# A change to a kernel

A Trainium2 kernel in raw Bass. Each change is traced through the code before it is run; then its result is given, and at the end why.

## The inputs

From the reference program:

~~~python
D_MODEL = 1024
BATCH = 1
SEQ = 512
DEPTH = 1
CHUNK = 64
Q_BLOCK = 128
ROPE_THETA = 10000.0
NORM_EPS = 1e-6
DA_HEADS = 8
DA_HEAD_DIM = 64
DA_V_DIM = 2 * DA_HEAD_DIM
DA_QK_WIDTH = DA_HEADS * 2 * DA_HEAD_DIM
DA_V_WIDTH = DA_HEADS * DA_V_DIM
ML_HEADS = 4
ML_INNER = 2 * D_MODEL
ML_HEAD_DIM = ML_INNER // ML_HEADS
ML_CONV = 4
ML_QKV_BLOCK = 4
MEM_LEN = 256
CA_HEADS = 4
CA_HEAD_DIM = D_MODEL // CA_HEADS
CA_WIDTH = CA_HEADS * CA_HEAD_DIM
N_BRANCH = 3
IN_SIZES = (DA_QK_WIDTH, DA_QK_WIDTH, DA_V_WIDTH, ML_INNER, ML_INNER, CA_WIDTH, N_BRANCH * D_MODEL)
IN_WIDTH = DA_QK_WIDTH * 2 + DA_V_WIDTH + ML_INNER * 2 + CA_WIDTH + N_BRANCH * D_MODEL
N_EXPERTS = 32
TOP_K = 4
D_FF = D_MODEL
SWIGLU_LIMIT = 7.0
SWIGLU_ALPHA = 1.702
kernel_name = 'hybrid_diffattn_mlstm_memxattn_moe_block'
~~~

The reference program's inputs, by name, type and shape:

~~~text
x: float32 [1, 512, 1024]
mem: float32 [1, 256, 1024]
attn_norm_g: float32 [1, 1024]
w_in: float32 [1, 1024, 11264]
b_gate: float32 [1, 3072]
da_q_norm_g: float32 [1, 64]
da_k_norm_g: float32 [1, 64]
da_lambda_q1: float32 [1, 64]
da_lambda_k1: float32 [1, 64]
da_lambda_q2: float32 [1, 64]
da_lambda_k2: float32 [1, 64]
da_subln_g: float32 [1, 128]
ml_conv_w: float32 [1, 4, 2048]
ml_conv_b: float32 [1, 2048]
ml_wq: float32 [1, 512, 4, 4]
ml_wk: float32 [1, 512, 4, 4]
ml_wv: float32 [1, 512, 4, 4]
ml_w_if: float32 [1, 6144, 8]
ml_b_if: float32 [1, 8]
ml_out_norm_g: float32 [1, 2048]
ml_skip: float32 [1, 2048]
mem_norm_g: float32 [1, 1024]
ca_w_kv: float32 [1, 1024, 2048]
ca_q_norm_g: float32 [1, 256]
ca_k_norm_g: float32 [1, 256]
w_branch_da: float32 [1, 1024, 1024]
w_branch_ml: float32 [1, 2048, 1024]
w_branch_ca: float32 [1, 1024, 1024]
w_out: float32 [1, 1024, 1024]
ffn_norm_g: float32 [1, 1024]
router_w: float32 [1, 1024, 32]
router_b: float32 [1, 32]
w_gate_up: float32 [1, 32, 1024, 2048]
b_gate_up: float32 [1, 32, 2048]
w_down: float32 [1, 32, 1024, 1024]
b_down: float32 [1, 32, 1024]
~~~

## The kernel

This version passes the check below. Parts that the changes do not touch are left out, as marked.

~~~python
import math
from contextlib import ExitStack
import numpy as np
import concourse.bass as bass
from concourse import mybir
F32 = mybir.dt.float32
I32 = mybir.dt.int32
R32 = mybir.dt.float32r
ALU = mybir.AluOpType
ACT = mybir.ActivationFunctionType
AX = mybir.AxisListType.X
ds = bass.ds
P = 128
D = 1024
S = 512
KT = D // P
TT = S // P
# ... lines 18 to 20 left out
DH, DV, NH = 64, 128, 8
# ... lines 22 to 26 left out
LAMBDA_INIT = 0.8 - 0.6 * math.exp(-0.3 * 0)
# ... lines 28 to 42 left out
class Chain:
    def __init__(self, eng, sem):
        self.eng, self.sem, self.n = eng, sem, 0
    def __call__(self, op):
        self.n += 1
        op.then_inc(self.sem, 1)
        self.eng.wait_ge(self.sem, self.n)
    def restart(self):
        if self.n:
            self.eng.sem_clear(self.sem)
        self.n = 0
class Core:
    def __init__(self, nc, ctx, A):
# ... lines 56 to 58 left out
        self.banks = [ctx.enter_context(nc.psum_tensor(f"bank{i}", [P, 512], F32)) for i in range(8)]
# ... lines 60 to 73 left out
    def sem(self, name):
        self.sems.append(self.nc.alloc_semaphore(name))
        return self.sems[-1]
# ... lines 77 to 88 left out
def hold(K, pool, sem, n):
    pool.wait_ge(sem, n)
    pool.sem_inc(K.held, 1)
# ... lines 92 to 94 left out
def refill(K, sp, q, i):
    sp.dma_start(K.wraw[:, i, :], K.A["w_units"][ds(q * 4 + i, 1)].rearrange("o p n -> (o p) n")).then_inc(K.s_unit[i], 16)
def unit_hi(K, act, q, i):
    act.wait_ge(K.s_unit[i], q * 16 + 16)
    K.nc.scalar.activation(K.whi[:, i, :], K.wraw[:, i, :], ACT.Copy).then_inc(K.s_whi, 1)
def unit_lo(K, dve, q, i):
    dve.wait_ge(K.s_whi, q * 4 + (i + 1))
    K.nc.vector.tensor_tensor(K.wlo[:, i, :], K.wraw[:, i, :], K.whi[:, i, :].bitcast(F32), ALU.subtract).then_inc(K.s_wlo, 1)
@staged
def stage_prep(K, ctx):
# ... lines 105 to 110 left out
    s_const, s_in, s_ss, s_rs, s_xs, s_xT, s_hi, s_lo = (
        K.sem("prep_" + n) for n in ("const", "in", "ss", "rs", "xs", "xT", "hi", "lo"))
    s_in = [s_in] + [K.sem(f"prep_in{t}") for t in range(1, TT + MT)]
    src = [(x_sb, t, A["x"], t) for t in range(TT)] + [(m_sb, t, A["mem"], t) for t in range(MT)]
    kept = [(K.xnH, K.xnL, K.banks[k][:], k, "g_attn") for k in range(KT)] + \
           [(K.memH, K.memL, K.banks[k][:, 0:M], k, "g_mem") for k in range(KT)]
    with nc.Block() as block:
        @block.sync
        def _(sp):
# ... lines 120 to 123 left out
            sp.dma_start(K.rope[:], A["rope"]).then_inc(s_const, 16)
# ... lines 125 to 168 left out
        def _(dve):
# ... lines 170 to 173 left out
            for i in range(2):
                g = K.dag[:, i, :]
                g1, g2 = g[:, 0:32].unsqueeze(1).broadcast_to([P, TT, 32]), g[:, 32:64].unsqueeze(1).broadcast_to([P, TT, 32])
                cos, sin = K.rope[:, :, 0:32], K.rope[:, :, 32:64]
# ... lines 178 to 189 left out
def stage_da(K, ctx):
    nc, A = K.nc, K.A
    sb = lambda n, s: K.sb("da_" + n, s, ctx=ctx)
# ... lines 193 to 198 left out
    qk = sb("qk", [P, TT, 256])
    sq, raw, t1, t2 = (sb(n, [P, 256]) for n in ("sq", "raw", "t1", "t2"))
    ss, rs = sb("ss", [P, TT, 4]), sb("rs", [P, TT, 4])
    E = [[sb(f"E{i}{c}", [P, S]) for c in range(2)] for i in range(2)]
    a, aT = sb("a", [P, S]), sb("aT", [P, S])
    mx, rl = sb("mx", [P, 2]), sb("rl", [P, 2])
    nm, l = ([sb(n + str(i), [P, 2]) for i in range(2)] for n in ("nm", "l"))
    osq, oss, ors, on = sb("osq", [P, P]), sb("oss", [P, TT]), sb("ors", [P, TT]), sb("on", [P, TT, P])
# ... lines 207 to 216 stand in the diff
            for par in range(2):
                body(hp * 2 + par, par, True, True)
            end()
        for par in range(2):
            body(NH - 2 + par, par, par == 0, False)
        end()
    def chunk(t, i):
        return t[:, 2 * i:2 * i + 2, :].rearrange("p k n -> p (k n)")
    with nc.Block() as block:
        @block.sync
        def _(sp):
            for i in range(4):
                refill(K, sp, 0, i)
            with sp.Fori(1, NH // 2) as hp:
                for par in range(2):
# ... lines 232 to 253 stand in the diff
                    pe.wait_ge(s_exp, START + n * 8)
                for c in range(2):
                    for i in range(TT):
                        mm = nc.tensor.transpose(qkb[c][:, i * P:(i + 1) * P], qk[:, i, c * P:(c + 1) * P], K.ident[:])
                mm.then_inc(s_qkT, 1)
            def scores(h, par, i):
                if i < 2:
                    pe.wait_ge(s_qkTe, h + 1)
                    pe.wait_ge(s_kTe, h + 1)
# ... lines 263 to 267 left out
            def pv(h, par, i):
                pe.wait_ge(s_aTe, START + h * 4 + (i + 1))
                pe.wait_ge(s_on, START + h * 4 + i)
                for j in range(i + 1):
                    mm = nc.tensor.matmul(ob[:, i * P:(i + 1) * P], aT[:, j * P:(j + 1) * P], v[par][:, j, :],
                                          start=(j == 0), stop=(j == i))
                mm.then_inc(s_pv, 1)
            def body(h, par, more, more2):
# ... lines 276 to 283 stand in the diff
                    pe.wait_ge(s_aTe, START + h * 4 + i)
                    if i == 0:
                        pe.wait_ge(s_yTe, START + h)
# ... lines 287 to 306 stand in the diff
        def _(act):
            def keep_proj(n, par, i):
                act.wait_ge(s_proj, n * 4 + (i + 1))
                act.wait_ge(s_pjD, n * 4 + i)
                nc.scalar.activation(sq[:], pj[i % 2][:, 0:256], ACT.Square)
                nc.scalar.activation(raw[:], pj[i % 2][:, 0:256], ACT.Copy)
                nc.scalar.activation(v[par][:, i, :], pj[i % 2][:, 256:384], ACT.Copy).then_inc(s_pjA, 1)
            def keep_qkT(n, par):
                act.wait_ge(s_qkT, n + 1)
                nc.scalar.activation(qT[par][:], qkb[0][:], ACT.Copy).then_inc(s_qkTe, 1)
            def keep_o(h, i):
                act.wait_ge(s_pv, START + h * 4 + (i + 1))
                act.wait_ge(s_oss, START + h * 4 + i)
                if i == 0:
                    act.wait_ge(s_yT, START + h)
                nc.scalar.activation(osq[:], ob[:, i * P:(i + 1) * P], ACT.Square,
                                     accum_out=oss[:, i:i + 1]).then_inc(s_oss, 1)
                nc.scalar.activation(on[:, i, :], ob[:, i * P:(i + 1) * P], ACT.Copy).then_inc(s_on, 1)
# ... lines 325 to 329 left out
                    nc.scalar.activation(E[e][c][:, 0:n], Sb[e][c][:, 0:n], ACT.Exp, bias=nm[e][:, c:c + 1], scale=scale,
                                         accum_out=l[e][:, c:c + 1]).then_inc(s_exp, 1)
            def slab_hi(n, par, i):
                if i == 0:
                    act.wait_ge(s_w[par], 16 if isinstance(n, int) else (n - par) * 8 + 16)
                nc.scalar.activation(chunk(shi[par], i), chunk(slab[par], i), ACT.Copy).then_inc(s_wh, 1)
            def body(h, par, more, more2):
                for i in range(TT):
# ... lines 338 to 345 stand in the diff
                    if i:
                        keep_o(h, i - 1)
                    if more2:
# ... lines 349 to 361 stand in the diff
            nc.scalar.activation(K.lamv[:, 2:4], K.lamv[:, 0:2], ACT.Exp).then_inc(K.s_lam, 1)
            for i in range(TT):
                keep_proj(0, 0, i)
# ... lines 365 to 370 stand in the diff
            for used in (s_on, s_exp, s_aTe, s_yTe, s_oss, s_yT, s_a, s_pv, s_aT):
                pool.sem_inc(used, START)
            chain = Chain(pool, K.chains["pool"])
            def rotate(n, i):
                hold(K, pool, s_ss, n * 4 + (i + 1))
                chain(rstd(pool, nc, chain, rs[:, i, :], ss[:, i, :], DH, K.half[:, 0:4]))
                hold(K, pool, s_pjD, n * 4 + (i + 1))
                if i == 0:
                    hold(K, pool, s_qkT, n)
                nc.gpsimd.tensor_tensor(qk[:, i, :].rearrange("p (g d) -> p g d", g=4),
                                        t1[:].rearrange("p (g d) -> p g d", g=4),
                                        rs[:, i, :].unsqueeze(2).broadcast_to([P, 4, DH]), ALU.mult).then_inc(s_rope, 1)
            def o_rstd(h):
# ... lines 384 to 398 stand in the diff
        def _(dve):
            chain = Chain(dve, K.chains["dve"])
            def rope(n, i):
                dve.wait_ge(s_pjA, n * 4 + (i + 1))
                nc.vector.tensor_reduce(ss[:, i, :], sq[:].rearrange("p (g d) -> p g d", g=4), AX,
                                        ALU.add).then_inc(s_ss, 1)
                dve.wait_ge(s_rope, n * 4 + i)
                src = raw[:].rearrange("p (g c d) -> p g c d", g=2, c=2)
                d1 = t1[:].rearrange("p (g c d) -> p g c d", g=2, c=2)
                d2 = t2[:].rearrange("p (g c d) -> p g c d", g=2, c=2)
                C, Sn = K.ropeC[:, i, :, :], K.ropeS[:, i, :, :]
                nc.vector.tensor_tensor(d1, src, C.unsqueeze(2).broadcast_to([P, 2, 2, DH]), ALU.mult)
                nc.vector.tensor_tensor(d2[:, :, :, 0:32], src[:, :, :, 32:64],
                                        Sn[:, :, 0:32].unsqueeze(2).broadcast_to([P, 2, 2, 32]), ALU.mult)
                chain(nc.vector.tensor_tensor(d2[:, :, :, 32:64], src[:, :, :, 0:32],
                                              Sn[:, :, 32:64].unsqueeze(2).broadcast_to([P, 2, 2, 32]), ALU.mult))
                nc.vector.tensor_tensor(t1[:], t1[:], t2[:], ALU.add).then_inc(s_pjD, 1)
            def negmax(h, i, wait=True):
# ... lines 417 to 425 left out
            def keep_kT(n, par):
                dve.wait_ge(s_qkT, n + 1)
                nc.vector.tensor_copy(kT[par][:], qkb[1][:]).then_inc(s_kTe, 1)
            def slab_lo(n, par, i):
                dve.wait_ge(s_wh, n * 4 + (i + 1))
                nc.vector.tensor_tensor(slo[par][:, i * 768:(i + 1) * 768], chunk(slab[par], i),
                                        chunk(shi[par], i).bitcast(F32), ALU.subtract).then_inc(s_wl, 1)
            def body(h, par, more, more2):
                for i in range(TT):
                    n, e = (i + 1) * P, i % 2
                    if i + 1 < TT:
                        negmax(h, i + 1)
                    dve.wait_ge(s_exp, START + h * 8 + (2 * i + 2))
                    dve.wait_ge(s_a, START + h * 4 + i)
                    chain(nc.vector.reciprocal(rl[:], l[e][:]))
                    chain(nc.vector.tensor_tensor(rl[:, 1:2], rl[:, 1:2], K.lamv[:, 4:5], ALU.mult))
                    dve.wait_ge(s_aT, START + h * 4 + i)
# ... lines 443 to 454 stand in the diff
                dve.wait_ge(s_on, START + h * 4 + 4)
                nc.vector.tensor_tensor(on[:], on[:], ors[:].unsqueeze(2).broadcast_to([P, TT, P]),
                                        ALU.mult).then_inc(s_onr, 1)
                if more:
                    negmax(h + 1, 0)
                dve.wait_ge(s_yT, START + h + 1)
# ... lines 461 to 466 stand in the diff
            chain(nc.vector.tensor_tensor(K.lamv[:, 4:5], K.lamv[:, 3:4], K.lamv[:, 2:3], ALU.subtract))
            chain(nc.vector.tensor_scalar(K.lamv[:, 4:5], K.lamv[:, 4:5], -LAMBDA_INIT, None, ALU.add))
            for i in range(TT):
                rope(0, i)
# ... lines 471 to 476 stand in the diff
def stage_ca(K, ctx):
    nc, A = K.nc, K.A
    sb = lambda n, s: K.sb("ca_" + n, s, ctx=ctx)
    PAIRS = CAH // 2
    rows = [("k", 0), ("k", 1), ("q", 0), ("q", 1), ("q", 2), ("q", 3), ("v", 0), ("v", 1)]
    NR, NQK = len(rows), 6
    raw, sq = sb("raw", [P, NQK, 512]), sb("sq", [P, CAD])
    ss, rs = sb("ss", [P, NQK, 2]), sb("rs", [P, NQK, 2])
# ... lines 485 to 490 left out
    (s_use, s_row, s_rowA, s_rs, s_nrm, s_tr, s_trk, s_S, s_nm, s_exp, s_p, s_pT, s_pTk, s_y, s_yk, s_yd) = (
        K.sem("ca_" + n) for n in ("unit_used", "row", "row_kept", "rstd", "normed", "turned", "turned_kept", "scores",
                                   "negmax", "exp", "p", "pT", "pT_kept", "y", "y_kept", "y_da_stored"))
    scale = CAD ** -0.5
    KINDS = {"k": (0, 2, 0, 2), "q": (1, 4, 2, 6), "v": (2, 2, 0, 8)}
    def score_bank(n, t):
        return K.banks[1] if n and t % 2 else K.banks[6]
    def row_bank(r):
        return K.banks[r if r < NQK else r - NQK]
    with nc.Block() as block:
# ... lines 501 to 512 stand in the diff
        def _(pe):
            def part(n, what, i):
                kind, tiles, bank, _ = KINDS[what]
                q = 3 * n + kind
                if i == 0:
                    if what == "k" and n:
                        pe.wait_ge(s_rowA, NR * n)
                    if what == "q" and n:
                        pe.wait_ge(s_trk, 2 * n - 1)
                    if what == "v":
                        pe.wait_ge(s_rowA, NR * n + 2)
                pe.wait_ge(K.s_wlo, q * 4 + i + 1)
                H, L = (K.xnH, K.xnL) if what == "q" else (K.memH, K.memL)
                for t in range(tiles):
                    for j in range(2):
                        k, w, x = 2 * i + j, slice(j * 512, (j + 1) * 512), slice(t * P, (t + 1) * P)
                        out = K.banks[bank + t][:]
                        nc.tensor.matmul(out, H[:, k, x], K.whi[:, i, w], start=(k == 0), stop=False)
                        nc.tensor.matmul(out, H[:, k, x], K.wlo[:, i, w], start=False, stop=False)
                        mm = nc.tensor.matmul(out, L[:, k, x], K.whi[:, i, w], start=False, stop=(k == KT - 1))
                    if i == 3:
                        mm.then_inc(s_row, 1)
                if i < 3:
                    mm.then_inc(s_use, 1)
            def group(n, what):
                for i in range(4):
                    part(n, what, i)
# ... lines 540 to 553 left out
            def scores(n, t):
# ... lines 555 to 557 left out
                elif n == 0:
                    pe.wait_ge(s_exp, g)
                elif t == 1:
                    pe.wait_ge(s_rowA, NR * n + NR)
# ... lines 562 to 575 left out
                                             K.ident[:])
                mm.then_inc(s_pT, 1)
            def pv(n):
                pe.wait_ge(s_pTk, TT * n + TT)
                for j in range(4):
                    g = 4 * n + j
                    if j >= 2:
                        pe.wait_ge(s_yk, g - 1)
                    for m in range(MT):
# ... lines 585 to 591 stand in the diff
            group(1, "k")
            for t in range(TT):
                scores(0, t)
                part(1, "q", t)
                turn_p(0, t)
            part(1, "v", 0)
            pv(0)
            for i in range(1, 4):
                part(1, "v", i)
            turn(1)
            scores(1, 0)
            for t in range(TT):
                if t + 1 < TT:
                    scores(1, t + 1)
                turn_p(1, t)
            pv(1)
        @block.scalar
# ... lines 609 to 615 stand in the diff
                if n:
                    act.wait_ge(s_tr, 2 * n)
                act.wait_ge(s_rowA, NR * n + r)
                for j in range(2):
                    nc.scalar.activation(sq[:], row_bank(r)[:, j * CAD:(j + 1) * CAD], ACT.Square,
                                         accum_out=ss[:, r, j:j + 1]).then_inc(K.chains["act"], 1)
                    act.wait_ge(K.chains["act"], (NQK * n + r) * 2 + j + 1)
                nc.scalar.activation(raw[:, r, :], row_bank(r)[:], ACT.Copy).then_inc(s_rowA, 1)
            def keep_rows(n, what):
                _, tiles, _, last = KINDS[what]
                for r in range(last - tiles, last):
                    keep_row(n, r)
            def his(u0, u1):
                for u in range(u0, u1):
                    unit_hi(K, act, u // 4, u % 4)
            def exp(n, t):
# ... lines 632 to 634 left out
                    act.wait_ge(s_pT, g - 1)
                for j in range(2):
                    op = nc.scalar.activation(E[g % 2][:, j, :], score_bank(n, t)[:, j * M:(j + 1) * M], ACT.Exp,
                                              bias=nm[g % 2][:, j:j + 1], scale=scale, accum_out=l[g % 2][:, j:j + 1])
                op.then_inc(s_exp, 1)
            def keep_p(n, t):
                act.wait_ge(s_pT, TT * n + t + 1)
                if n:
# ... lines 643 to 651 stand in the diff
            his(15, 19)
            keep_rows(1, "k")
            his(19, 20)
            exp(0, 0)
            for t in range(TT):
                keep_p(0, t)
                if t + 1 < TT:
                    exp(0, t + 1)
                    his(20 + t, 21 + t)
            keep_rows(1, "q")
            his(23, 27)
            keep_rows(1, "v")
            exp(1, 0)
            for t in range(TT):
                if t + 1 < TT:
                    exp(1, t + 1)
                keep_p(1, t)
            act.sem_clear(K.chains["act"])
        @block.gpsimd
        def _(pool):
            chain = Chain(pool, K.chains["pool"])
            for n in range(PAIRS):
                for r in range(NQK):
                    pool.wait_ge(s_rowA, NR * n + r + 1)
                    if n:
                        pool.wait_ge(s_nrm, NQK * (n - 1) + r + 1)
                    rstd(pool, nc, chain, rs[:, r, :], ss[:, r, :], CAD, K.half[:, 0:2]).then_inc(s_rs, 1)
            chain.restart()
        @block.vector
        def _(dve):
            chain = Chain(dve, K.chains["dve"])
# ... lines 683 to 689 left out
            def los(u0, u1):
                for u in range(u0, u1):
                    unit_lo(K, dve, u // 4, u % 4)
# ... lines 693 to 702 left out
            def negmax(n, t):
# ... lines 704 to 707 left out
                nc.vector.tensor_scalar(nm[g % 2][:], mx[g % 2][:], -scale, None, ALU.mult).then_inc(s_nm, 1)
            def share(n, t):
                g = TT * n + t
                dve.wait_ge(s_exp, g + 1)
                chain(nc.vector.reciprocal(rl[g % 2][:], l[g % 2][:]))
                nc.vector.tensor_tensor(E[g % 2][:], E[g % 2][:], rl[g % 2][:].unsqueeze(2).broadcast_to([P, 2, M]),
                                        ALU.mult).then_inc(s_p, 1)
            def keep_y(n):
# ... lines 716 to 724 stand in the diff
            los(15, 19)
            negmax(0, 0)
            norm_rows(1, 0, 2)
            los(19, 20)
            share(0, 0)
            for t in range(1, TT):
                negmax(0, t)
                share(0, t)
                los(19 + t, 20 + t)
            keep_y(0)
            norm_rows(1, 2, NQK)
            los(23, 27)
            keep_turned(1)
            negmax(1, 0)
            for t in range(TT):
                if t + 1 < TT:
                    negmax(1, t + 1)
# ... lines 742 to 745 left out
def stage_ml(K, ctx):
# ... lines 747 to 751 left out
    first, second, third, fourth = K.y_daT, sb("second", [P, 2048]), sb("third", [P, 2048]), sb("fourth", [P, 2560])
# ... lines 753 to 755 left out
    bqk = first[:].rearrange("p (w g n) -> p w g n", w=2, g=NX)
    kT = first[:, 0:2048].rearrange("p (c s) -> p c s", c=CT)
    sd = first[:, 2048:4096].rearrange("p (c s) -> p c s", c=CT)
    av, Mx, em = (first[0:4, 2048 + i * S:2048 + (i + 1) * S] for i in range(3))
# ... lines 760 to 772 left out
    pj, vb, G = K.banks[0:2], K.banks[3:7], K.banks[2]
    Sb, nb = K.banks[2:4], K.banks[4:6] + K.banks[2:4]
    den, hTb, selb, colb = K.banks[6], (K.banks[7], K.banks[6]), K.banks[3:7], K.banks[7]
    (s_c, s_bqk, s_bv, s_hc, s_pad, s_pj, s_pjk, s_B, s_Bk, s_conv, s_xc, s_W2, s_v, s_vk, s_G, s_f, s_e, s_row, s_turn,
     s_negM, s_dl, s_dw, s_S, s_sdw, s_sd, s_den, s_c1, s_num, s_w1, s_pw, s_hn, s_sx, s_hT, s_u, s_y) = (
        K.sem("ml_" + n) for n in (
            "const", "blocks_qk", "blocks_v", "cols", "pad", "proj", "proj_kept", "bq", "bq_kept", "conv", "xc", "W2",
# ... lines 780 to 787 left out
    at = {what: n for n, what in enumerate(order)}
# ... lines 789 to 796 left out
    with nc.Block() as block:
        @block.sync
        def _(sp):
# ... lines 800 to 806 left out
            for u in range(QX * 4 + 4, QZ * 4 + 20):
                sp.wait_ge(s_pj, user(u - 4) + 1)
                refill(K, sp, u // 4, u % 4)
# ... lines 810 to 812 left out
        def _(pe):
            def slot(what):
                n = at[what]
                if n >= 2:
                    pe.wait_ge(s_pjk, n - 1)
                return pj[n % 2][:]
            def project(what, u):
                out = slot(what)
                pe.wait_ge(K.s_wlo, u + 1)
                i = u % 4
                for k in range(KT):
                    w = slice(k * P, (k + 1) * P)
                    nc.tensor.matmul(out, K.whi[:, i, w], K.xnH[:, k, :], start=(k == 0), stop=False)
                    nc.tensor.matmul(out, K.wlo[:, i, w], K.xnH[:, k, :], start=False, stop=False)
                    mm = nc.tensor.matmul(out, K.whi[:, i, w], K.xnL[:, k, :], start=False, stop=(k == KT - 1))
# ... lines 828 to 863 left out
            def scores(h, j):
# ... lines 865 to 870 left out
                elif j == 1 and h == 0:
                    pe.wait_ge(s_negM, MLH)
                elif j >= 2:
# ... lines 874 to 879 left out
            def rows():
                pe.wait_ge(s_row, 1)
# ... lines 882 to 905 left out
            def turn(h):
                pe.wait_ge(s_hn, h * TT + TT)
                for c in range(CT):
                    if c >= 2:
                        pe.wait_ge(s_u, h * CT + (c - 1))
                    elif h == 0:
# ... lines 912 to 916 left out
            for g in range(NX):
# ... lines 918 to 925 left out
                elif g > 5:
# ... lines 927 to 956 left out
        def _(act):
            def took(what):
                act.wait_ge(s_pj, at[what] + 1)
                return pj[at[what] % 2][:]
            def hi(u):
                unit_hi(K, act, u // 4, u % 4)
# ... lines 963 to 972 left out
            def keep_kq(h, c0, c1):
                for c in range(c0, c1):
                    if c == 0 and h:
                        act.wait_ge(s_S, h * TT)
                    elif c == 0:
# ... lines 978 to 1016 left out
            nc.scalar.activation(em, em, ACT.Exp, scale=-1.0).then_inc(s_row, 1)
# ... lines 1018 to 1065 left out
        def _(dve):
            chain = Chain(dve, K.chains["dve"])
            def lo(u):
                unit_lo(K, dve, u // 4, u % 4)
# ... lines 1070 to 1118 left out
            for h in range(MLH):
# ... lines 1120 to 1157 left out
                for c in range(CT):
# ... lines 1159 to 1161 left out
                    elif h and c < 2 and u + 2 < QZ * 4 + 18:
# ... lines 1163 to 1169 left out
def stage_mix(K, ctx):
# ... lines 1171 to 1175 left out
    whi, wlo = K.whi, K.wlo
# ... lines 1177 to 1180 left out
    s_half, s_acast, s_asplit, s_g, s_sg, s_y, s_m, s_add, s_o, s_h, s_x = (K.sem("mix_" + n) for n in (
# ... lines 1182 to 1206 left out
    G = [rt(f"spots{h}", at, 8 * P)[:].rearrange("p (k t r) -> p k t r", k=TOPK, t=2) for h, at in enumerate((4096, 0))]
# ... lines 1208 to 1211 left out
    K.combT, K.bdn = combT, bdn
# ... lines 1213 to 1223 left out
    (s_wx, s_xhi, s_xlo, s_c, s_ss, s_rs, s_hn, s_hd, s_tr, s_trk, s_lg, s_ind, s_pos, s_ex, s_exd, s_rw, s_oh, s_li,
     s_first, s_nb, s_off, s_cb, s_cbT, s_b1, s_bh, s_mhi, s_mlo) = (K.sem("rt_" + n) for n in (
         "out_units", "out_units_hi", "out_units_lo", "const", "sumsq", "rstd", "hn", "hn_stored", "hnT", "hnT_kept",
         "logits", "chosen", "places", "shifted", "exp", "told", "spots", "listed", "first", "blocks", "offsets",
# ... lines 1228 to 1233 left out
    H = [slice(2 * h, 2 * h + 2) for h in range(2)]
    wide4 = wide[:].rearrange("p (k t e) -> p k t e", k=TOPK, t=TT)
    share = K.rec[:].bitcast(F32).rearrange("p (t k f) -> p k t f", t=TT, k=TOPK)[:, :, :, 2]
    with nc.Block() as block:
        @block.sync
        def _(sp):
            def pairs(q):
                for i in range(RING):
                    sp.wait_ge(s_y if i % 2 else s_g, q * 2 + (i // 2 - 1))
                    refill(K, sp, q + Q0, i)
# ... lines 1244 to 1252 left out
            with sp.Fori(0, 2) as it:
                for u in range(12):
# ... lines 1255 to 1259 left out
                    refill(K, sp, *unit(it * 3 + (ML0 // RING + 1 + Q0), u))
# ... lines 1261 to 1276 left out
        def _(pe):
            def product(bank, q, i, hi, lo, k0, depth, ready=None):
                pe.wait_ge(K.s_wlo, q * 4 + (Q0 * 4 + i + 1))
                for k in range(KT):
                    if ready is not None:
                        pe.wait_ge(s_asplit, ready + k + 1)
                    w = slice(k * P, (k + 1) * P)
                    x = slice((k0 + k) * S, (k0 + k + 1) * S)
                    wl, xl = wlo[:, i, w], lo[:, x]
                    nc.tensor.matmul(bank[:], whi[:, i, w], hi[:, x], start=(k0 + k == 0), stop=False)
                    nc.tensor.matmul(bank[:], whi[:, i, w], xl, start=False, stop=False)
# ... lines 1288 to 1315 left out
            def out(bank, t, j, wh, wl):
                for k in range(2):
                    a = slice((2 * j + k) * S + t * P, (2 * j + k) * S + (t + 1) * P)
                    w = slice(k * 512, (k + 1) * 512)
# ... lines 1320 to 1325 left out
            def out_right(t, behind=()):
                for j in range(4):
                    if t == 0:
                        pe.wait_ge(s_xlo, j + 1)
                    w = slice(j * 1024, (j + 1) * 1024)
# ... lines 1331 to 1347 left out
            for j in range(4):
                pe.wait_ge(K.s_wlo, Q0 * 4 + OUT0 + j + 1)
                pe.wait_ge(s_asplit, MIX + 2 * j + 2)
                for t in range(TT):
                    out(ob[t], t, j, whi[:, j, :], wlo[:, j, :])
# ... lines 1353 to 1395 left out
        def _(act):
# ... lines 1397 to 1406 left out
            for kind, nxt, first in ((0, YCA, 0), (1, YML, KT // 2)):
                if kind:
                    act.wait_ge(s_y, KT)
                with act.Fori(first, first + KT // 2) as it:
                    for i in range(2):
                        unit_hi(K, act, *unit(it + Q0, 2 * i + 2))
                        unit_hi(K, act, *unit(it + Q0, 2 * i + 3))
                        tile_hi(nxt, it * 2 + (i - 2 * first))
# ... lines 1415 to 1419 left out
            with act.Fori(0, 2) as it:
                for i in range(4):
                    for n in range(3):
                        unit_hi(K, act, *unit(it * 3 + (ML0 // RING + Q0), 3 * i + 2 + n))
# ... lines 1424 to 1427 left out
            for g in range(2, 4):
                unit_hi(K, act, *unit(OUT0 // RING + Q0, g))
            act.wait_ge(s_y, 3 * KT)
            act.wait_ge(s_wx, 16)
            for u in range(4):
                w = slice(u * 1024, (u + 1) * 1024)
# ... lines 1434 to 1463 left out
        def _(pool):
            for used in (s_sg, s_m, s_add):
                pool.sem_inc(used, START)
# ... lines 1467 to 1483 left out
            nc.gpsimd.tensor_copy(K.moe_LG[:, 0:1], K.first[:, 0, 0:1]).then_inc(K.s_LG, 1)
# ... lines 1485 to 1490 left out
        def _(dve):
# ... lines 1492 to 1505 left out
            for kind, nxt, first in ((0, YCA, 0), (1, YML, KT // 2)):
                with dve.Fori(first, first + KT // 2) as it:
                    for i in range(2):
                        unit_lo(K, dve, *unit(it + Q0, 2 * i + 2))
                        unit_lo(K, dve, *unit(it + Q0, 2 * i + 3))
                        tile_lo(dve, nxt, it * 2 + (i - 2 * first))
                        combine(it * 2 + i, i, it * 2 + (i - 2 * first), kind)
            for k in range(KT, 2 * KT):
                tile_lo(dve, YML, k)
            with dve.Fori(0, 2) as it:
                for i in range(4):
                    for n in range(3):
                        unit_lo(K, dve, *unit(it * 3 + (ML0 // RING + Q0), 3 * i + 2 + n))
                    combine(it * 4 + (2 * KT + i), i % 2, it * 4 + i, 2)
                    tile_lo(dve, MIX, it * 4 + i)
            for g in range(2, 4):
                unit_lo(K, dve, *unit(OUT0 // RING + Q0, g))
            for u in range(4):
                w = slice(u * 1024, (u + 1) * 1024)
# ... lines 1525 to 1538 left out
            nc.vector.memset(K.first[:], 0)
# ... lines 1540 to 1611 left out
            into = lambda f: K.first[:, :, f]
# ... lines 1613 to 1636 left out
def stage_moe(K, ctx):
# ... lines 1638 to 1652 left out
    (s_hi, s_lo, s_use, s_LS, s_XT, s_XTh, s_XTl, s_sel, s_sg, s_cl, s_a, s_aT, s_aTh, s_aTl,
     s_ys, s_sc, s_LO, s_bd, s_h1) = (K.sem("moe_" + n) for n in (
         "unit_hi", "unit_lo", "unit_used", "list_late", "XT", "XT_hi", "XT_lo", "bias_row",
         "silu", "up_clipped", "a", "aT", "aT_hi", "aT_lo", "y", "scattered", "over_list", "bias_down", "h1"))
    CAPPED = ALPHA * LIMIT / (1.0 + math.exp(-ALPHA * LIMIT))
# ... lines 1658 to 1660 left out
    def count(n, pos):
        if isinstance(n, int) and n == 0:
            return pos + 5 if pos < 4 else pos + 1
        if isinstance(n, int) and n == NE:
            return 12 * NE + pos - 3
        return n * 12 + (pos + 1)
    def exists(n, pos):
        if isinstance(n, int) and n == 0:
            return pos not in DOWN
        if isinstance(n, int) and n == NE:
            return pos in DOWN
        return True
    def ring(n, pos):
        if isinstance(n, int) and n == 0 and pos >= 8:
# ... lines 1675 to 1679 left out
    def hi(act, n, pos):
# ... lines 1681 to 1683 left out
        if isinstance(n, int) and n == 0:
            if pos in (10, 11):
                act.wait_ge(s_use, count(0, pos - 8))
        elif isinstance(n, int) and n == 1 and pos in (2, 3):
            act.wait_ge(s_use, count(0, pos + 8))
        elif not (isinstance(n, int) and n == NE and pos >= 6):
            act.wait_ge(s_use, count(n, pos - 6) if pos >= 6 else count(n - 1, pos + 6))
# ... lines 1691 to 1697 left out
    def unit(pe, done, pos, ring, bank, xh, xl, k0, start, stop):
        pe.wait_ge(s_lo, done)
        for k in range(4):
            w = slice(k * HF, (k + 1) * HF)
            x = slice((k0 + k) * P, (k0 + k + 1) * P)
# ... lines 1703 to 1705 left out
        mm.then_inc(s_use, 1)
    def turn_x(pe, n):
        pe.wait_ge(s_Xg, n * 16 + 16)
        if not (isinstance(n, int) and n < 2):
# ... lines 1710 to 1713 left out
    def up(pe, n, par, j, places):
# ... lines 1715 to 1717 left out
        if j % 2 == 0 and not (isinstance(n, int) and n == 0):
# ... lines 1719 to 1738 left out
    def turn_a(pe, n, half):
        pe.wait_ge(s_a, n * 2 + (half + 1))
        if not (isinstance(n, int) and n == 0):
# ... lines 1742 to 1753 left out
    def keep_x_hi(act, n, par):
        act.wait_ge(s_XT, n + 1)
        if not (isinstance(n, int) and n < 2):
            act.wait_ge(s_use, n * 12 - 12)
# ... lines 1758 to 1766 left out
    def silu(act, n, half, ready):
        act.wait_ge(s_use, ready)
        if not (isinstance(n, int) and n == 0 and half == 0):
            act.wait_ge(s_a, n * 2 + half)
        nc.scalar.activation(sg[:], Hb[2 * half][:], ACT.Silu, scale=ALPHA).then_inc(s_sg, 1)
    def swiglu(dve, n, half, ready):
        dve.wait_ge(s_use, ready)
        if not (isinstance(n, int) and n == 0 and half == 0):
# ... lines 1775 to 1779 left out
        if not (isinstance(n, int) and n == 0):
# ... lines 1781 to 1783 left out
    def keep_a_hi(act, n, half, free):
        act.wait_ge(s_aT, START + n * 2 + (half + 1))
        if not (isinstance(n, int) and n == 0):
            act.wait_ge(s_use, free)
        nc.scalar.activation(aTh[:, half * HF:(half + 1) * HF], Tb[half][:], ACT.Copy,
                             scale=1.0 / ALPHA).then_inc(s_aTh, 1)
    def keep_a_lo(dve, n, half):
        dve.wait_ge(s_aTh, n * 2 + (half + 1))
        cols = slice(half * HF, (half + 1) * HF)
        nc.vector.scalar_tensor_tensor(aTl[:, cols], Tb[half][:], 1.0 / ALPHA, aTh[:, cols].bitcast(F32), ALU.mult,
                                       ALU.subtract).then_inc(s_aTl, 1)
    def weigh(act, n, j, ready):
        act.wait_ge(s_use, ready)
        if j == 0:
            act.wait_ge(s_LS, n + 1)
            if not (isinstance(n, int) and n == 0):
# ... lines 1800 to 1805 left out
    def fetch(pool, n, entries):
        if not (isinstance(n, int) and n == 0):
# ... lines 1808 to 1811 left out
    def bias_row(pool, n, par, e, free):
        if free is not None:
            hold(K, pool, s_use, free)
        nc.gpsimd.tensor_copy(sel[par][:], K.moe_pick[:, ds(e, 1)].broadcast_to([P, P])).then_inc(s_sel, 1)
    def late(pool, n, entries):
        if not (isinstance(n, int) and n == 0):
# ... lines 1818 to 1829 left out
    with nc.Block() as block:
        @block.sync
        def _(sp):
            def refill(n, first=False):
                for pos in range(12):
                    if first and pos in DOWN:
                        continue
                    sp.wait_ge(s_use, count(n, pos))
                    load(sp, n if pos in DOWN else n + 1, pos)
                    if first and pos == 1:
                        sp.wait_ge(s_h1, 2 * TT)
                        sp.dma_start(A["out"].rearrange("(t p) d -> p t d", p=P), h1).then_inc(K.s_acc, 16)
            refill(0, True)
            with sp.Fori(1, NE - 1) as n:
                refill(n)
            for pos in DOWN:
                sp.wait_ge(s_use, count(NE - 1, pos))
                load(sp, NE - 1, pos)
            def item(i, n):
                e = sp.value_load(K.over_sb[0:1, ds(i * 2, 1)], min_val=0, max_val=NE - 1)
                sp.wait_ge(s_use, i * 12 + B)
# ... lines 1851 to 1855 left out
        def _(pe):
            def turn(n, par, more):
# ... lines 1858 to 1863 left out
                if more:
# ... lines 1865 to 1890 left out
        def _(act):
# ... lines 1892 to 1896 left out
            def turn(n, par, more):
                for slot in range(12):
# ... lines 1899 to 1906 left out
                    if slot == 10:
                        silu(act, n, 1, count(n, 9))
                        if more:
# ... lines 1910 to 1935 left out
            def item(i, n):
                base = i * 12 + B
                def item_hi(q):
                    pos = ORDER[q]
                    act.wait_ge(s_w[pos], n * 16 + 16)
                    act.wait_ge(s_use, base + (q - 5 if q >= 6 else 0))
# ... lines 1942 to 1955 left out
        def _(pool):
            pool.sem_inc(s_hi, 8)
            pool.sem_inc(s_lo, 8)
            pool.sem_inc(s_use, 4)
            pool.sem_inc(s_aT, START)
            pool.sem_inc(s_aTl, START)
            listed = lambda e: K.first[:, ds(e, 1), :]
            pool.sem_inc(s_sel, 2)
            def turn(n, par, more):
                if more:
# ... lines 1966 to 2002 left out
        def _(dve):
# ... lines 2004 to 2008 left out
            def turn(n, par, more):
                for slot in range(12):
# ... lines 2011 to 2018 left out
                    if slot == 10:
                        if more:
# ... lines 2021 to 2059 left out
def program(nc, A):
    with ExitStack() as ctx:
        K = Core(nc, ctx, A)
        K.half = K.sb("half", [P, 16])
        K.ones = K.sb("ones", [P, P])
        K.lamv = K.sb("lamv", [P, 8])
        K.over_sb, K.nover = K.sb("over_sb", [1, OVER * 2], I32), K.sb("nover", [1, 1], I32)
        K.first = K.sb("first", [P, NE, 4], I32)
        K.s_lam = K.sem("lambda")
        K.held = nc.alloc_semaphore("pool_waits")
        K.lists = nc.dram_tensor("lists", [LROWS, 4], I32, kind="Internal").ap()
        K.over = nc.dram_tensor("over", [OVER, 2], I32, kind="Internal").ap()
        K.hn_d = nc.dram_tensor("hn_d", [S, D], F32, kind="Internal").ap()
        K.y_daT = K.sb("y_daT", [P, NH * S])
        K.h1 = K.y_daT[:]
        K.rec, K.orec = K.sb("rec", [P, 16 * 4], I32), K.sb("orec", [NE, 3 * 2], I32)
        K.idx, K.oidx, K.moe_LG = K.sb("idx", [P, 16], I32), K.sb("oidx", [NE, 3], I32), K.sb("moe_LG", [P, 4], I32)
        K.yda_d = nc.dram_tensor("yda_d", [P, NH * S], F32, kind="Internal").ap()
        with ExitStack() as c0:
            K.y_caT = K.sb("y_caT", [P, NH * S], ctx=c0)
            K.xnH, K.xnL = (K.sb(n, [P, KT, S], R32, ctx=c0) for n in ("xnH", "xnL"))
            wraw, K.whi = K.sb("unit_raw", [P, 4 * KT * P], ctx=c0), K.sb("unit_hi", [P, 4, KT * P], R32, ctx=c0)
            K.wraw = wraw[:].rearrange("p (u n) -> p u n", u=4)
            K.wlo = K.rounded("unit_lo", wraw)[:].rearrange("p (u n) -> p u n", u=4)
            K.s_unit = [nc.alloc_semaphore(f"unit{i}") for i in range(4)]
            K.s_whi, K.s_wlo, K.s_yda = (nc.alloc_semaphore(n) for n in ("unit_hi", "unit_lo", "y_da_back"))
            with ExitStack() as c1:
                K.memH, K.memL = (K.sb(n, [P, KT, M], R32, ctx=c1) for n in ("memH", "memL"))
                with ExitStack() as c2:
                    K.da_slab = [K.sb(f"da_slab{i}", [P, KT, 384], ctx=c2) for i in range(2)]
                    K.s_daw = [nc.alloc_semaphore(f"da_slab{i}") for i in range(2)]
                    K.rope = K.sb("rope", [P, TT, 64], ctx=c2)
# ... lines 2092 to 2121 left out
def layouts(x, mem, attn_norm_g, w_in, b_gate, da_q_norm_g, da_k_norm_g, da_lambda_q1, da_lambda_k1,
# ... lines 2123 to 2141 left out
    rope = np.concatenate([np.cos(ang), np.sin(ang)], axis=1).astype(np.float32)
    out["rope"] = rope.reshape(TT, P, 64).transpose(1, 0, 2)
# ... lines 2144 to 2146 left out
    qs, ks, vs = slabs(q, P), slabs(k, P), slabs(v, P)
    out["w_qkv"] = np.concatenate([qs, ks, vs], axis=3)
# ... lines 2149 to 2223 left out
~~~

## The check

Each version is built for the chip and then run in the instruction-level simulator with its race detector on. The run must end, and the outputs must be finite and agree with the reference within bounds. A version can fail by a data race, a semaphore race, a deadlock, NaN or inf, wrong values, a read of memory that it has not written, or a refusal by the build. The simulator fills memory that was never written with NaN and refuses most reads of bytes that still belong to an earlier tile.

## Change 1, to the kernel above

~~~diff
--- before.py
+++ after.py
@@ -207,10 +207,9 @@
     pj, aTb, ob, qkb = K.banks[0:2], K.banks[4], K.banks[5], K.banks[6:8]
     Sb = [K.banks[2:4], qkb]
     (s_proj, s_pjA, s_pjD, s_ss, s_rope, s_qkT, s_qkTe, s_S, s_nm, s_exp, s_a, s_aT, s_aTe, s_pv, s_oss,
-     s_ors, s_on, s_yT, s_yTe, s_wh, s_wl, s_onr, s_kTe) = (K.sem("da_" + n) for n in (
+     s_ors, s_on, s_yT, s_yTe, s_wh, s_wl, s_onr, s_kTe, s_ku) = (K.sem("da_" + n) for n in (
          "proj", "proj_used_act", "proj_used_dve", "sumsq", "rotated", "qkT", "qT_kept", "scores",
-         "negmax", "exp", "a", "aT", "aT_kept", "pv", "o_sumsq", "o_rstd", "o_kept", "yT", "yT_kept", "slab_hi", "slab_lo", "o_scaled", "kT_kept"))
-    projs = {0: [0], 1: [1], 2: [2, 3], 3: []}
+         "negmax", "exp", "a", "aT", "aT_kept", "pv", "o_sumsq", "o_rstd", "o_kept", "yT", "yT_kept", "slab_hi", "slab_lo", "o_scaled", "kT_kept", "k_unit_used"))
     scale = DH ** -0.5
     def heads(eng, body, end):
         with eng.Fori(0, NH // 2 - 1) as hp:
@@ -232,22 +231,36 @@
                     sp.wait_ge(s_proj, (hp * 2 + (par - 1)) * TT)
                     sp.dma_start(slab[par][:], A["w_qkv"][ds(hp * 2 + par, 1)].rearrange("o p k n -> (o p) k n")
                                  ).then_inc(s_w[par], 16)
+            for i in range(4):
+                sp.wait_ge(s_ku, i + 1)
+                refill(K, sp, 1, i)
         @block.tensor
         def _(pe):
-            def proj(n, par, i, first):
-                if not (first and i < 2):
+            def proj(n, par, i, ks=range(KT)):
+                if 0 in ks and not (isinstance(n, int) and n == 0 and i < 2):
                     pe.wait_ge(s_pjA, n * 4 + (i - 1))
-                if i == 0 and not first:
-                    pe.wait_ge(s_wl, n * 4 + 4)
-                for k in range(KT):
-                    if first and i == 0 and k % 2 == 0:
-                        pe.wait_ge(s_wl, k // 2 + 1)
+                for k in ks:
+                    if i == 0 and k % 2 == 0:
+                        pe.wait_ge(s_wl, n * 4 + (k // 2 + 1))
                     xh, xl = (x[:, k, i * P:(i + 1) * P] for x in (K.xnH, K.xnL))
                     bank, wh, wl = pj[i % 2][:, 0:384], shi[par][:, k, :], slo[par][:, k * 384:(k + 1) * 384]
                     nc.tensor.matmul(bank, xh, wh, start=(k == 0), stop=False)
                     nc.tensor.matmul(bank, xh, wl, start=False, stop=False)
                     mm = nc.tensor.matmul(bank, xl, wh, start=False, stop=(k == KT - 1))
-                mm.then_inc(s_proj, 1)
+                if KT - 1 in ks:
+                    mm.then_inc(s_proj, 1)
+            def ca_keys(u, t):
+                if u == 0:
+                    pe.wait_ge(s_pjA, NH * TT - 1 + t)
+                if t == 0:
+                    pe.wait_ge(K.s_wlo, u + 1)
+                for j in range(2):
+                    k, w, x = 2 * u + j, slice(j * 512, (j + 1) * 512), slice(t * P, (t + 1) * P)
+                    nc.tensor.matmul(pj[t][:], K.memH[:, k, x], K.whi[:, u, w], start=(k == 0), stop=False)
+                    nc.tensor.matmul(pj[t][:], K.memH[:, k, x], K.wlo[:, u, w], start=False, stop=False)
+                    mm = nc.tensor.matmul(pj[t][:], K.memL[:, k, x], K.whi[:, u, w], start=False, stop=(k == KT - 1))
+                if t == 1:
+                    mm.then_inc(s_ku, 1)
             def turn_qk(n, first=False):
                 pe.wait_ge(s_rope, n * 4 + 4)
                 if not first:
@@ -276,8 +289,14 @@
                 for i in range(TT):
                     if i + 1 < TT:
                         scores(h, par, i + 1)
-                    if more and projs[i]:
-                        proj(h + 1, 1 - par, projs[i][0], False)
+                    if i + 1 < TT:
+                        if more:
+                            proj(h + 1, 1 - par, i + 1)
+                        elif i == 0:
+                            ca_keys(1, 0)
+                            ca_keys(1, 1)
+                        else:
+                            ca_keys(2, i - 1)
                     if i:
                         pv(h, par, i - 1)
                     pe.wait_ge(s_a, START + h * 4 + (i + 1))
@@ -287,20 +306,27 @@
                     for j in range(i + 1):
                         mm = nc.tensor.transpose(aTb[:, j * P:(j + 1) * P], a[:, j * P:(j + 1) * P], K.ident[:])
                     mm.then_inc(s_aT, 1)
-                    if more:
-                        for t in projs[i][1:]:
-                            proj(h + 1, 1 - par, t, False)
+                if more2:
+                    proj(h + 2, par, 0, range(4))
+                else:
+                    ca_keys(0 if more else 3, 0)
                 pv(h, par, TT - 1)
                 if more:
                     turn_qk(h + 1)
+                if more2:
+                    proj(h + 2, par, 0, range(4, KT))
+                else:
+                    ca_keys(0 if more else 3, 1)
+                if more:
                     scores(h + 1, 1 - par, 0)
                 pe.wait_ge(s_onr, h + 1)
                 for i in range(TT):
                     mm = nc.tensor.transpose(aTb[:, i * P:(i + 1) * P], on[:, i, :], K.ident[:])
                 mm.then_inc(s_yT, 1)
             for i in range(TT):
-                proj(0, 0, i, True)
+                proj(0, 0, i)
             turn_qk(0, True)
+            proj(1, 1, 0)
             scores(0, 0, 0)
             heads(pe, body, lambda: None)
         @block.scalar
@@ -338,8 +364,8 @@
                     n = (i + 1) * P
                     if i + 1 < TT:
                         exps(h, i + 1)
-                    if more and projs[i]:
-                        keep_proj(h + 1, 1 - par, projs[i][0])
+                    if more and i + 1 < TT:
+                        keep_proj(h + 1, 1 - par, i + 1)
                     act.wait_ge(s_aT, START + h * 4 + (i + 1))
                     act.wait_ge(s_pv, START + h * 4 + i)
                     nc.scalar.activation(aT[:, 0:n], aTb[:, 0:n], ACT.Copy).then_inc(s_aTe, 1)
@@ -349,13 +375,15 @@
                         slab_hi(h + 2, par, i)
                     elif more:
                         unit_hi(K, act, 0, i)
-                    if more:
-                        for t in projs[i][1:]:
-                            keep_proj(h + 1, 1 - par, t)
+                    elif i % 2:
+                        act.wait_ge(s_ku, i // 2 + 1)
+                        unit_hi(K, act, 1, i // 2)
                 keep_o(h, TT - 1)
                 if more:
                     keep_qkT(h + 1, 1 - par)
                     exps(h + 1, 0)
+                if more2:
+                    keep_proj(h + 2, par, 0)
             for i in range(TT):
                 slab_hi(0, 0, i)
             act.wait_ge(K.s_lam, 1)
@@ -365,6 +393,7 @@
                 slab_hi(1, 1, i)
             keep_qkT(0, 0)
             exps(0, 0)
+            keep_proj(1, 1, 0)
             heads(act, body, lambda: None)
         @block.gpsimd
         def _(pool):
@@ -384,15 +413,15 @@
                 hold(K, pool, s_oss, START + h * 4 + 4)
                 rstd(pool, nc, chain, ors[:], oss[:], DV, K.half[:, 0:TT]).then_inc(s_ors, 1)
             def body(h, par, more, more2):
-                for i in range(TT):
-                    if more and projs[i]:
-                        rotate(h + 1, projs[i][0])
-                    if more:
-                        for t in projs[i][1:]:
-                            rotate(h + 1, t)
+                if more:
+                    for i in range(1, TT):
+                        rotate(h + 1, i)
                 o_rstd(h)
+                if more2:
+                    rotate(h + 2, 0)
             for i in range(TT):
                 rotate(0, i)
+            rotate(1, 0)
             chain.restart()
             heads(pool, body, chain.restart)
         @block.vector
@@ -443,12 +472,14 @@
                     chain(nc.vector.tensor_scalar(a[:, 0:n], E[e][1][:, 0:n], rl[:, 1:2], None, ALU.mult))
                     nc.vector.scalar_tensor_tensor(a[:, 0:n], E[e][0][:, 0:n], rl[:, 0:1], a[:, 0:n], ALU.mult,
                                                    ALU.add).then_inc(s_a, 1)
-                    if more:
-                        rope(h + 1, i)
+                    if more and i + 1 < TT:
+                        rope(h + 1, i + 1)
                     if more2:
                         slab_lo(h + 2, par, i)
                     elif more:
                         unit_lo(K, dve, 0, i)
+                    elif i % 2:
+                        unit_lo(K, dve, 1, i // 2)
                 if more:
                     keep_kT(h + 1, 1 - par)
                 dve.wait_ge(s_ors, h + 1)
@@ -461,6 +492,8 @@
                 y = K.y_daT[:, h * S:(h + 1) * S] if isinstance(h, int) else K.y_daT[:, ds(h * S, S)]
                 nc.vector.tensor_scalar(y, aTb[:], K.col("g_sub"), 1.0 - LAMBDA_INIT, ALU.mult,
                                         ALU.mult).then_inc(s_yTe, 1)
+                if more2:
+                    rope(h + 2, 0)
             for i in range(TT):
                 slab_lo(0, 0, i)
             dve.wait_ge(K.s_lam, 2)
@@ -471,6 +504,7 @@
                 slab_lo(1, 1, i)
             keep_kT(0, 0)
             negmax(0, 0, False)
+            rope(1, 0)
             chain.restart()
             heads(dve, body, chain.restart)
 @staged
@@ -501,12 +535,12 @@
         @block.sync
         def _(sp):
             sp.dma_start(K.yda_d, K.y_daT[:]).then_inc(s_yd, 16)
-            for u in range(4, 28):
+            for u in range(8, 28):
                 group, i = (u - 4) // 4, u % 4
                 if i < 3:
-                    sp.wait_ge(s_use, 3 * group + i + 1)
+                    sp.wait_ge(s_use, 3 * (group - 1) + i + 1)
                 else:
-                    sp.wait_ge(s_row, NR * (group // 3) + (2, 6, 8)[group % 3])
+                    sp.wait_ge(s_row, NR * (group // 3) + (0, 4, 6)[group % 3])
                 refill(K, sp, u // 4, i)
             sp.wait_ge(s_yd, 16)
         @block.tensor
@@ -585,7 +619,6 @@
                         mm = nc.tensor.matmul(yb[j % 2][:], v[n][:, m, j * P:(j + 1) * P], pT[:, j // 2 * 2 + m, :],
                                               start=(m == 0), stop=(m == MT - 1))
                     mm.then_inc(s_y, 1)
-            group(0, "k")
             group(0, "q")
             group(0, "v")
             turn(0)
@@ -609,7 +642,8 @@
         def _(act):
             def keep_row(n, r):
                 what, t = rows[r]
-                act.wait_ge(s_row, NR * n + r + 1)
+                if n or what != "k":
+                    act.wait_ge(s_row, NR * n + (r - 1))
                 if what == "v":
                     nc.scalar.activation(v[n][:, t, :], row_bank(r)[:], ACT.Copy).then_inc(s_rowA, 1)
                     return
@@ -643,9 +677,9 @@
                     act.wait_ge(s_y, 4 * n)
                 nc.scalar.activation(pT[:, :, t * P:(t + 1) * P], pTb[:].rearrange("p (j q) -> p j q", j=4),
                                      ACT.Copy).then_inc(s_pTk, 1)
-            his(4, 7)
+            his(6, 8)
             keep_rows(0, "k")
-            his(7, 11)
+            his(8, 11)
             keep_rows(0, "q")
             his(11, 15)
             keep_rows(0, "v")
@@ -716,9 +750,9 @@
                 for j in range(4):
                     dve.wait_ge(s_y, 4 * n + j + 1)
                     nc.vector.tensor_copy(K.y_caT[:, ds((4 * n + j) * S, S)], yb[j % 2][:]).then_inc(s_yk, 1)
-            los(4, 7)
+            los(6, 8)
             norm_rows(0, 0, 2)
-            los(7, 11)
+            los(8, 11)
             norm_rows(0, 2, NQK)
             los(11, 15)
             keep_turned(0)
~~~

### Trace

1. The diff, hunk by hunk.
- New semaphore `s_ku`; `projs` is removed.
- sync: `refill(K, sp, 1, i)` after `s_ku >= i+1`, into `K.wraw[:, i]`.
- tensor: `proj` takes `ks` and per-pair `s_wl` waits. `ca_keys` writes banks 0 and 1. Body projects tiles 1 to 3 of h+1 and tile 0 of h+2 in two halves. The prologue gains `proj(1, 1, 0)`.
- scalar: `keep_proj(h+1, i+1)`, then at the end `keep_proj(h+2, par, 0)`; `unit_hi(1, i//2)` in head 7.
- gpsimd: `rotate(h+1, 1..3)`, `o_rstd`, `rotate(h+2, 0)`.
- vector: `rope` is moved likewise; `unit_lo(1, i//2)` in head 7.
- stage_ca: `group(0, "k")` is gone; refills start at 8; the `s_use`, `s_row`, `his` and `los` numbers shift.

2. `proj` and its bank. The wait is `s_pjA >= n*4 + (i-1)`. For n=1, i=0 that is 3, so tile (0,2), the last user of bank 0, is kept. For n=2, i=0 it is 7, tile (1,2), which scalar keeps in body 0 at i=1. For n=7, i=1 it is 28, tile (6,3). `start=(k == 0)` opens the group and `stop` closes it at k=7; between the halves PE writes banks 5, 6 and 7 only. The Trainium skill says a first matmul clears bits of its own bank only, so the open group in bank 0 keeps its partial sum.

3. Are the weights there when the halves run? `slab_lo(h+2, par, i)` runs in body h for i=0..3, giving `s_wl` up to (h+2)*4+4. The first half asks for +1 and +2, the second for +3 and +4. The slab_hi before it overwrites `shi[par]`, last read by `proj(h, par, 3)` in body h-1; scalar waited for that through `keep_proj(h, 3)`. The slab load for head n waits for `s_proj >= (n-1)*4`, all tiles of heads to n-2, which still holds since the tile order is unchanged.

4. Does `keep_proj(h+2, par, 0)` destroy `v[par]` while `pv(h, par, 3)` reads it? The parity is the same, and pv with i=3 reads `v[par][:, 0, :]`. On scalar, `keep_o(h, TT - 1)` comes earlier and waits for `s_pv >= START + h*4 + 4`, incremented by the last matmul of that pv. The write follows the read.

5. The scratch `sq`, `raw`, `t1`. `keep_proj(h+2, 0)` waits for `s_pjD >= (h+2)*4`, which `rope(h+1, 3)` reaches at i=2. `rope(h+2, 0)` waits for `s_rope >= (h+2)*4`, rotate(h+1,3). Its earlier write of `ss[:, 0]` follows `rope(h+1, 3)`, which waited for `s_rope >= (h+1)*4+3`, so the old reader rotate(h+1,0) is done.

6. `qk`. `rotate(h+2, 0)` overwrites `qk[:, 0]` after holding for `s_qkT >= h+2`, which is `turn_qk(h+1)` done; PE issues that in body h. In the prologue `rotate(1, 0)` holds for 1, from `turn_qk(0)`. Tiles 1 to 3 follow on the same pool queue, behind that hold.

7. Could the prologue hang? PE: turn_qk(0), proj(1,1,0), scores(0,0,0). The projection needs `s_wl` 5 to 8, from `slab_lo(1, 1, i)`, which vector issues before `keep_kT` and which needs only scalar's `slab_hi(1, 1, i)`, ahead of `keep_qkT`. Then scores, `negmax`, `exps`, `keep_proj(1,1,0)`, `rope(1,0)`, `rotate(1,0)` follow one another. No cycle.

8. Could a body end hang? PE: first half, pv(3), turn_qk(h+1), second half, scores(h+1,0), wait `s_onr`. turn_qk needs rotate(h+1,3), before `o_rstd` on pool. Vector reaches `rope(h+2,0)` only after `s_yT`; that needs `s_onr`, which vector gave earlier. Scalar's `keep_proj(h+2,0)` is after `exps(h+1,0)`, fed by scores and by `negmax(h+1,0)`, issued before vector's `s_yT` wait. Each wait points backward. The restart clears come after chain waits, as each chained op is awaited; the unchained rstd op in `o_rstd` feeds another semaphore.

9. `ca_keys`. Head 6: u=0, t=0 and 1, waiting `s_pjA` 31 and 32, tiles (7,2) and (7,3), the last readers of banks 0 and 1. Head 7: u=1 at i=0, u=2 at i=1 and 2, u=3 at the end. All eight pairs run once, k from 0 to 7, `start` at k=0 and `stop` at k=7. `K.s_wlo >= u+1` comes from `unit_lo(K, dve, 0, i)` in head 6. The operands `memH`, `memL`, `whi`, `wlo` are those of the old `part`, and the outputs are 512 fp32, one bank.

10. Unit refill. `wraw` and `wlo` are tied by `K.rounded`, whose body is left out; even if they share bytes, `refill(1, i)` waits for `s_ku >= i+1`, incremented by the last matmul of unit i. Scalar waits for `s_ku` 1 and 2 before rewriting `whi[:, 0]` and `whi[:, 1]`; `s_unit` 32 follows the refill. In head 7 at i=1 PE has run u=0, and at i=3 it has run u=1. Units 6 and 7 are written in stage_ca, past the stage boundary, as is the handover of banks 0 and 1 to `keep_row(0, 0)` and `(0, 1)`. The `staged` wrapper is not printed, but stage buffers are freed and reallocated across it.

11. stage_ca counts. `s_wlo` enters at 6; `los(6, 8)` brings 8, and `q` needs 5 to 8. Refill u=8: group 1, `s_use >= 1`, unit 4 of q. u=11: `s_row >= 4`, all q rows. u=15: 6, the v rows. u=16: `s_use >= 7`, unit 12. u=19: `s_row >= 8`, k of pair 1. u=23: 12; u=27: 14. All match the order q, v, k, q, v. `keep_row` waits: r=2 gives 1, r=6 gives 5, n=1 r=0 gives 7, each the right increment. `s_rowA` still counts 8 per pair, so pool and `part(0, "v")`, waiting for 2 before reusing banks 0 and 1, see old numbers.

12. Can stage_ca stall? Scalar: his(6,8), k rows, his(8,11), q rows, his(11,15), v rows. Units 8 to 10 need `s_use` 1 to 3, from q parts using units 4 to 6, all ready. Unit 11 needs `s_row` 4, after unit 7. Units 12 to 14 need v parts 0 to 2. Vector's norm_rows between them needs only rows already kept.

13. Weighing: no step left an open fault. The riskiest new access is the write of `v[par][:, 0, :]` for head h+2, closed by `act.wait_ge(s_pv, START + h * 4 + (i + 1))` in `keep_o(h, TT - 1)`. The remaining risk lies in the hidden stage wrapper and in register pressure from the extra loop waits. The forecast is a pass.

Verdict before the run: it passes the check (chance of passing: 84 in 100).

### Result

The version passed the check. It also gave the right result on a Trainium2 chip.

## Why change 1 passed

A near version failed with a semaphore race:

~~~text
SemaphoreRace: PE (I-2561) increments semaphore 114:ca_row from 2 to 3 and is not ordered after Activation (I-3007)'s wait for it >= 1, which can be met by Pool (I-3195) (incremented it to 2) and also by this update: on hardware the wait may pass after either.
~~~

From that version to this one:

~~~diff
--- before.py
+++ after.py
@@ -541,5 +541,5 @@
                     sp.wait_ge(s_use, 3 * (group - 1) + i + 1)
                 else:
-                    sp.wait_ge(s_row, NR * (group // 3) + (2, 6, 8)[group % 3])
+                    sp.wait_ge(s_row, NR * (group // 3) + (0, 4, 6)[group % 3])
                 refill(K, sp, u // 4, i)
             sp.wait_ge(s_yd, 16)
@@ -643,5 +643,6 @@
             def keep_row(n, r):
                 what, t = rows[r]
-                act.wait_ge(s_row, NR * n + r + 1)
+                if n or what != "k":
+                    act.wait_ge(s_row, NR * n + (r - 1))
                 if what == "v":
                     nc.scalar.activation(v[n][:, t, :], row_bank(r)[:], ACT.Copy).then_inc(s_rowA, 1)
@@ -703,5 +704,4 @@
         @block.gpsimd
         def _(pool):
-            pool.sem_inc(s_row, 2)
             chain = Chain(pool, K.chains["pool"])
             for n in range(PAIRS):
~~~

The weakest place is the count `s_row` in stage_ca once `group(0, "k")` is gone. Pair 0's two k rows now reach banks 0 and 1 through `ca_keys` in stage_da, so no matmul in stage_ca increments `s_row` for them.

The near version kept the old numbers and let Pool stand in for those rows with `pool.sem_inc(s_row, 2)`. Its Activation wait `>= 1`, from `act.wait_ge(s_row, NR * n + r + 1)` at n=0, r=0, could be met by Pool's step to 2 or by PE's q-row increment. The message names exactly that: PE's increment from 2 to 3 is not ordered after the wait. The deciding rule comes from the message: an increment that could also meet a wait in place of one that the wait counts must be ordered after the wait or after the increments that the wait counts.

Here PE alone increments `s_row` in the printed lines. `if n or what != "k":` drops the wait for pair 0's k rows, and `NR * n + (r - 1)` counts the rest: 1 to 4 for q, 5 and 6 for v, 7 and 8 for the next k rows. The refills follow with `(0, 4, 6)[group % 3]`. All increments come from one engine, whose matmuls the Trainium skill says complete in program order. The reads of banks 0 and 1 for pair 0's k rows carry no `s_row` wait, but `his(6, 8)` stands before them: its wait for `K.s_unit[3]` at 32 needs `refill(K, sp, 1, 3)`, which waits for `s_ku >= 4`, given by the last `ca_keys` matmul.

The trace in hindsight. Step 11 decided it, by recounting `s_row` and `s_use` against the order q, v, k, q, v. It treated them as counts and did not ask which engines could meet each wait, the question the near version's run raises; step 13 named `v[par][:, 0, :]` as the riskiest access instead. Recounted: r=2 waits for 1, r=6 for 5, the second pair's first k row for 7; refill 16 waits for `s_use >= 7`, refill 27 for `s_row >= 14`. Step 10's handover of banks 0 and 1 rested on the left-out wrapper, where the printed `s_ku` and `K.s_unit[3]` waits already order it, and "register pressure" in step 13 was a guess; the simulator pass and the right result on the chip, two separate findings, bear out neither as a fault.

To carry over. When producers of a counted semaphore move to an earlier stage, one cure is to renumber or drop the waits on it, as here; in any case check that each increment that could meet a wait in place of one it counts is ordered after the wait or after the increments it counts.
